# A change to a kernel

A Trainium2 kernel in Tile. Each change is traced through the code before it is run; then its result is given, and at the end why.

## The inputs

From the reference program:

~~~python
D_MODEL = 1024
BATCH = 1
SEQ = 512
DEPTH = 2
GRID_W = 64
CTX_LEN = 256
N_MIXERS = 2
N_MOD = 9
D_FF = 2816
GMLP_D_FF = 6 * D_MODEL
GMLP_HALF = GMLP_D_FF // 2
CHUNK = 128
GMLP_GROUPS = 8
HEAD_DIM = 128
N_HEADS = D_MODEL // HEAD_DIM
N_KV_HEADS = 2
Q_DIM = N_HEADS * HEAD_DIM
KV_DIM = N_KV_HEADS * HEAD_DIM
ROPE_THETA = 10000.0
Q_BLOCK = 128
LN_EPS = 1e-5
RMS_EPS = 1e-6
ALPHA = (2.0 * DEPTH) ** 0.25
BETA = (8.0 * DEPTH) ** -0.25
N_A = (DEPTH + 1) // 2
N_B = DEPTH // 2
kernel_name = "hybrid_gmlp_gqa_macaron_deepnorm_dit"
_drawn_inputs = setup_inputs
def setup_inputs(seed: int = 0) -> dict:
    key = jax.random.key(seed)
    ks = jax.random.split(key, 20)
    f32 = jnp.float32
    nrm = lambda k, shape, s: jax.random.normal(k, shape, f32) * s
    return {
        "x": nrm(ks[0], (BATCH, SEQ, D_MODEL), 1.0),
        "c": nrm(ks[1], (BATCH, D_MODEL), 1.0),
        "ctx": nrm(ks[2], (BATCH, CTX_LEN, D_MODEL), 1.0),
        "c_ctx": nrm(ks[3], (D_MODEL,), 1.0),
        "w_mod": nrm(ks[4], (DEPTH, D_MODEL, N_MOD * D_MODEL), D_MODEL ** -0.5),
        "b_mod": nrm(ks[5], (DEPTH, N_MOD * D_MODEL), 0.02),
        "ln_g": 1.0 + nrm(ks[6], (DEPTH, 3, D_MODEL), 0.02),
        "ln_b": nrm(ks[7], (DEPTH, 3, D_MODEL), 0.02),
        "ffn_w_in": nrm(ks[8], (DEPTH, 2, D_MODEL, 2 * D_FF), D_MODEL ** -0.5),
        "ffn_w_out": nrm(ks[9], (DEPTH, 2, D_FF, D_MODEL), BETA * D_FF ** -0.5),
        "gmlp_w_in": nrm(ks[10], (N_A, D_MODEL, GMLP_D_FF), D_MODEL ** -0.5),
        "gmlp_ln_g": 1.0 + nrm(ks[11], (N_A, GMLP_HALF), 0.02),
        "gmlp_ln_b": nrm(ks[12], (N_A, GMLP_HALF), 0.02),
        "gmlp_w_s": nrm(ks[13], (N_A, GMLP_GROUPS, CHUNK, CHUNK), CHUNK ** -0.5),
        "gmlp_b_s": 1.0 + nrm(ks[14], (N_A, GMLP_GROUPS, CHUNK), 0.02),
        "gmlp_w_out": nrm(ks[15], (N_A, GMLP_HALF, D_MODEL), BETA * GMLP_HALF ** -0.5),
        "attn_w_qkv": nrm(ks[16], (N_B, D_MODEL, Q_DIM + 2 * KV_DIM), D_MODEL ** -0.5),
        "attn_q_norm": 1.0 + nrm(ks[17], (N_B, HEAD_DIM), 0.02),
        "attn_k_norm": 1.0 + nrm(ks[18], (N_B, HEAD_DIM), 0.02),
        "attn_w_o": nrm(ks[19], (N_B, Q_DIM, D_MODEL), BETA * Q_DIM ** -0.5),
    }
def setup_inputs(seed=0):
    import zlib
    import numpy as np
    out = dict(_drawn_inputs(seed))
    spreads = {}
    factors = {'ctx': 6.167,
     'b_mod': 3.42,
     'gmlp_ln_g': 8.0,
     'gmlp_ln_b': 8.0,
     'gmlp_b_s': 8.0,
     'attn_q_norm': 8.0,
     'attn_k_norm': 8.0}
    for name, (base, spread) in spreads.items():
        noise = np.random.default_rng([zlib.crc32(name.encode()), seed]).standard_normal(out[name].shape)
        drawn = base * np.exp(spread * noise) if base else spread * noise
        out[name] = __import__('jax').numpy.asarray(drawn.astype(out[name].dtype))
    for name, factor in factors.items():
        out[name] = (out[name] * factor).astype(out[name].dtype)
    return out
~~~

## The kernel

This version passes the check below. Parts that the changes do not touch are left out, as marked.

~~~python
import concourse.bass as bass
import concourse.tile as tile
from concourse import bass_isa, mybir
from concourse.masks import make_identity
F32 = mybir.dt.float32
F32R = mybir.dt.float32r
AF = mybir.ActivationFunctionType
ALU = mybir.AluOpType
AX = mybir.AxisListType
P = 128
D = 1024
KD = D // P
LAT = 512
CTX = 256
NB_LAT = LAT // P
NB_CTX = CTX // P
NB = NB_LAT + NB_CTX
# ... lines 18 to 22 left out
GMLP_GROUPS = 8
HEAD_DIM = 128
N_HEADS = 8
N_KV = 2
GRID_W = 64
# ... lines 28 to 32 left out
class Backbone:
    def __init__(self, tc, io):
        self.tc, self.nc, self.io = tc, tc.nc, io
# ... lines 36 to 39 left out
            tc.tile_pool(name="main", bufs=1) as self.main,
# ... lines 41 to 45 left out
    def bank(self):
        return self.psum.tile([P, 512], F32, tag="ps", name="ps")
    def t3(self, *shape):
        return self.main.tile([P, *shape], F32, tag="t3", bufs=5, name="t3")
    def mid(self, *shape):
        return self.main.tile([P, *shape], F32R, tag="mid", bufs=4, name="mid")
    def raw(self, *shape):
        return self.main.tile([P, *shape], F32, tag="raw", bufs=4, name="raw")
    def sm(self, shape, name, bufs=4, dt=F32):
        if shape == [P]:
            name, bufs = "s512", 5
        elif shape == [2, P]:
            name, bufs = "s1024", 2
        return self.small.tile([P, *shape], dt, tag=name, name=name, bufs=bufs)
    def weight_order(self):
        io = self.io
# ... lines 62 to 79 left out
        for g in range(GMLP_GROUPS):
            for j in range(3 * g, 3 * g + 3):
                seq.append(wi[:, :, j * P : j * P + P])
            for j in range(3 * g, 3 * g + 3):
                seq.append(io["gmlp_w_out"][0][j * P : j * P + P, :])
        ffn(0, 1)
        ffn(1, 0)
        wq = io["attn_w_qkv"][0].rearrange("(k p) f -> p k f", p=P)
        for o in (1024, 0, 512):
            for q in range(4):
                seq.append(wq[:, 2 * q : 2 * q + 2, o : o + 512])
        for h in range(N_HEADS):
            seq.append(io["attn_w_o"][0][h * P : h * P + P, :])
        ffn(1, 1)
        self.wseq, self.wpos, self.wready = seq, 0, []
    def load_weight(self):
# ... lines 96 to 98 left out
        src = self.wseq[self.wpos]
        self.wpos += 1
        raw = self.raw(1024)
        dst = raw if len(src.shape) == 2 else raw[:, :].rearrange("p (a b) -> p a b", b=src.shape[2])
        nc.sync.dma_start(dst, src)
        w = self.main.tile([P, 2, 1024], F32R, tag="w", bufs=6, name="w")
        nc.scalar.copy(w[:, 0], raw)
        nc.vector.tensor_tensor(w[:, 1], raw, w[:, 0].bitcast(F32), ALU.subtract)
        self.wready.append(w)
    def next_weight(self):
        while len(self.wready) < PREFETCH + 1 and self.wpos < len(self.wseq):
# ... lines 110 to 116 stand in the diff
        nc, io = self.nc, self.io
        wm = io["w_mod"][l].rearrange("(k p) f -> p k f", p=P)
        is_gate = i % 3 == 2
        gate = None
        for half in range(2):
            o = i * D + half * 512
            acc = self.main.tile([P, 2, 512], F32, tag="acc", bufs=1, name="acc")
            if is_gate:
                nc.sync.dma_start(self.brow[0:1, :], io["b_mod"][l, o : o + 512].unsqueeze(0))
            for q in range(4):
                raw = self.raw(2, 512)
                nc.sync.dma_start(raw, wm[:, 2 * q : 2 * q + 2, o : o + 512])
                for kk in range(2):
                    k = 2 * q + kk
                    for c in range(nconds):
                        cs = self.cs[:, c * KD + k : c * KD + k + 1]
                        if k == 0 and not is_gate:
                            nc.vector.tensor_scalar(acc[:, c], raw[:, kk], cs, None, ALU.mult)
                        else:
                            prev = self.brow[:, :] if k == 0 else acc[:, c]
                            nc.vector.scalar_tensor_tensor(
                                acc[:, c], raw[:, kk], cs, prev, ALU.mult, ALU.add
                            )
                yield
            if is_gate:
                if gate is None:
                    gate = self.main.tile([P, 2, D], F32, tag="gate", bufs=1, name="gate")
# ... lines 144 to 148 left out
            else:
                for c in range(nconds):
                    bc = self.t3(512)
                    nc.gpsimd.partition_all_reduce(bc, acc[:, c], P, bass_isa.ReduceOp.add)
                    junk = self.sm([P], "junk", 2)
                    for kk in range(4):
                        j = i * KD + half * 4 + kk
                        nc.vector.scalar_tensor_tensor(
                            junk, bc[:, kk * P : kk * P + P], 1.0, self.ident, ALU.mult, ALU.mult,
                            accum_out=self.modT[l][:, c, j : j + 1],
# ... lines 159 to 166 left out
    def unit_gen(self):
        for sub in range(3 * DEPTH):
            l, i = sub // 3, 3 * (sub % 3)
            units = [(i, sub - 1), (i + 1, sub - 1), (i + 2, sub)]
# ... lines 171 to 175 left out
    def fill(self, n=1):
        for _ in range(n):
            next(self.filler, None)
# ... lines 179 to 182 left out
    def mod_vectors(self, l, i, nconds, prev):
        nc = self.nc
        A = self.sm([2, KD], "modA", 2)
        B = self.sm([2, KD], "modB", 2)
        shift = self.modT[l][:, 0:nconds, i * KD : (i + 1) * KD]
        scale = self.modT[l][:, 0:nconds, (i + 1) * KD : (i + 2) * KD]
        a, b = A[:, 0:nconds], B[:, 0:nconds]
        nc.vector.tensor_scalar(a, scale, 1.0, None, ALU.add)
        if prev is None:
            nc.vector.tensor_copy(b, shift)
        else:
            r = prev * KD
            bT = self.lnT[:, 1, r : r + KD].unsqueeze(1).to_broadcast([P, nconds, KD])
            gT = self.lnT[:, 0, r : r + KD].unsqueeze(1).to_broadcast([P, nconds, KD])
            nc.vector.tensor_tensor(b, a, bT, ALU.mult)
            nc.vector.tensor_tensor(b, b, shift, ALU.add)
            nc.vector.tensor_tensor(a, a, gT, ALU.mult)
        self.A, self.B = A, B
    def new_h(self):
        m = self.main
        self.hl = [m.tile([P, KD, LAT], F32R, tag="hA", bufs=2, name="hA") for _ in range(2)]
        self.hc = [m.tile([P, KD, CTX], F32R, tag="hB", bufs=2, name="hB") for _ in range(2)]
    def hblock(self, b):
        return (self.hl, b * P, 0) if b < NB_LAT else (self.hc, (b - NB_LAT) * P, 1)
    def make_h(self, b, halves=(0, 1)):
        nc = self.nc
        h, o, c = self.hblock(b)
        for half in halves:
# ... lines 211 to 219 stand in the diff
                s = slice(kk * P, kk * P + P)
                sc, bi = self.A[:, c, k : k + 1], self.B[:, c, k : k + 1]
                if kk % 2:
                    nc.scalar.activation(h32[:, s], ps[:, s], AF.Identity, bias=bi, scale=sc)
                else:
                    nc.vector.tensor_scalar(h32[:, s], ps[:, s], sc, bi, ALU.mult, ALU.add)
            hi = h[0][:, half * 4 : half * 4 + 4, o : o + P]
            lo = h[1][:, half * 4 : half * 4 + 4, o : o + P]
            src = h32[:, :].rearrange("p (k t) -> p k t", t=P)
            nc.scalar.copy(hi, src)
            nc.vector.tensor_tensor(lo, src, hi.bitcast(F32), ALU.subtract)
    def rstd(self, var, n, mul=None, eps=LN_EPS):
        nc = self.nc
        ve = self.sm([n], f"ve{n}")
        rs = self.sm([n], f"rs{n}")
        if mul is None:
            nc.vector.tensor_scalar(ve, var, eps, None, ALU.add)
        else:
# ... lines 238 to 258 stand in the diff
        nc.sync.dma_start(t, self.io[name][l, j].unsqueeze(0).to_broadcast([P, D]))
        if scale is not None:
            nc.scalar.mul(t, t, scale)
        return t
    def affine(self, l, j, blocks):
        nc = self.nc
        for name, op in (("ln_g", ALU.mult), ("ln_b", ALU.add)):
            row = self.ln_row(name, l, j, ALPHA)
            for b in range(blocks):
                for half in range(2):
                    s = slice(half * 512, half * 512 + 512)
                    nc.vector.tensor_tensor(self.z[b][:, s], self.z[b][:, s], row[:, s], op)
    def run_deferred(self):
# ... lines 272 to 296 stand in the diff
        for k in range(KD):
# ... lines 298 to 303 stand in the diff
        nc.scalar.copy(m[:, 0], t)
        nc.vector.tensor_tensor(m[:, 1], t, m[:, 0].bitcast(F32), ALU.subtract)
        return m
    def ffn(self, l, i, nblocks, fills, end):
        nc = self.nc
        ctx = nblocks > NB_LAT
        n = nblocks * P
        done = 0
        for ci, size in enumerate(FFN_CHUNKS):
            acts = []
            for f in range(size):
# ... lines 315 to 321 stand in the diff
                if ctx:
                    pc = self.bank()
                    self.in_proj(pc[:, 0:CTX], wg, self.hc)
                    self.in_proj(pc[:, CTX : 2 * CTX], wu, self.hc)
                    nc.scalar.activation(s[:, LAT:n], pc[:, 0:CTX], AF.Silu)
                    nc.vector.tensor_tensor(s[:, LAT:n], s[:, LAT:n], pc[:, CTX : 2 * CTX], ALU.mult)
                acts.append(self.act(self.split(s, n)))
                if done == 1:
                    self.run_deferred()
                self.fill(fills)
                done += 1
            if ci == 0:
# ... lines 334 to 347 stand in the diff
        nc, io = self.nc, self.io
        CC = GMLP_HALF // 512
# ... lines 350 to 367 stand in the diff
                nc.vector.bn_stats(vst[b][:, cc], v)
                nc.scalar.dma_start(spill[cc][b * P : b * P + P, :], v)
            if cc == 1:
                self.run_deferred()
            self.fill(fills)
        var = self.const.tile([P, NB], F32, name="v_var")
        mean = self.const.tile([P, NB], F32, name="v_mean")
        for b in range(NB):
            mv = self.sm([2], "mv")
# ... lines 377 to 379 left out
        rs = self.rstd(var, NB)
        nb = self.const.tile([P, NB], F32, name="v_nb")
        nc.vector.scalar_tensor_tensor(nb, mean, -1.0, rs, ALU.mult, ALU.mult)
        sg = [None]
        def group(g):
            wg = self.sm([P], "w_s", 2)
            nc.sync.dma_start(wg, io["gmlp_w_s"][0, g])
# ... lines 387 to 393 stand in the diff
            self.mm(ps[:, 0 : 2 * P], self.ones, wT, True, True)
            r = self.sm([P], "w_sR", 2)
            nc.vector.tensor_copy(r, ps[:, 0:P])
            nc.vector.tensor_tensor(r, r, ps[:, P : 2 * P], ALU.add)
            return wT, r, bs
        def normed(j):
            vr = self.t3(NB, P)
            src = spill[j // 4][:, (j % 4) * P : (j % 4) * P + P].rearrange("(b p) c -> p b c", p=P)
            nc.sync.dma_start(vr, src)
            for b in range(NB):
                nc.scalar.activation(
                    vr[:, b], vr[:, b], AF.Identity, bias=nb[:, b : b + 1], scale=rs[:, b : b + 1]
                )
            m = self.mid(2, NB, P)
# ... lines 408 to 419 stand in the diff
                    ps = self.bank()
                    for h in range(2):
                        b = 2 * bb + h
                        o = ps[:, h * 2 * P : (h + 1) * 2 * P]
                        self.mm(o, vn[:, 0, b], wT, True, False)
                        self.mm(o, vn[:, 1, b], wT, False, True)
                    mix.append(ps)
                wu = self.next_weight()
                pu, pc = self.bank(), self.bank()
                self.in_proj(pu, wu, self.hl)
                self.in_proj(pc[:, 0:CTX], wu, self.hc)
                base = self.sm([P], "base", 2)
                nc.vector.scalar_tensor_tensor(base, r, bch, bs, ALU.mult, ALU.add)
                S = self.t3(NB, P)
                bb3 = base[:, :].unsqueeze(1).to_broadcast([P, 2, P])
                for bb in range(NB // 2):
                    ph = mix[bb][:, :].rearrange("p (b s t) -> p b s t", s=2, t=P)
                    so = S[:, 2 * bb : 2 * bb + 2]
                    nc.vector.scalar_tensor_tensor(so, ph[:, :, 0], gch, bb3, ALU.mult, ALU.add)
                    nc.vector.scalar_tensor_tensor(so, ph[:, :, 1], gch, so, ALU.mult, ALU.add)
                u = self.t3(TOK)
                nc.scalar.activation(u[:, 0:LAT], pu, AF.Gelu)
# ... lines 442 to 474 stand in the diff
        cos = t[:, 0].unsqueeze(1).to_broadcast([P, nh, 64])
        sin = t[:, 1].unsqueeze(1).to_broadcast([P, nh, 64])
        x1, x2 = x[:, :, 0:64], x[:, :, 64:128]
        a, c = self.t3(nh, 64), self.t3(nh, 64)
        nc.vector.tensor_tensor(a, x2, sin, ALU.mult)
        nc.vector.tensor_tensor(c, x1, sin, ALU.mult)
        nc.vector.tensor_tensor(x1, x1, cos, ALU.mult)
        nc.vector.tensor_tensor(x1, x1, a, ALU.subtract)
        nc.vector.tensor_tensor(x2, x2, cos, ALU.mult)
# ... lines 484 to 616 stand in the diff
        make_identity(nc, self.ident)
        one = const.tile([P, 1], F32, name="one")
        nc.vector.memset(one, 1.0)
        self.ones = const.tile([P, P], F32R, name="ones")
        nc.scalar.copy(self.ones, one[:, :].to_broadcast([P, P]))
        self.mhalf = const.tile([P, 1], F32, name="mhalf")
# ... lines 623 to 625 left out
        self.cs = const.tile([P, 2 * KD], F32, name="cs")
        self.modT = [self.mod_tile(l) for l in range(DEPTH)]
        self.bmT = [const.tile([P, N_MOD * KD], F32, name=f"bmT{l}") for l in range(DEPTH)]
        self.lnT = const.tile([P, 2, DEPTH * 3 * KD], F32, name="lnT")
        self.sguT = const.tile([P, 48], F32, name="sguT")
        self.qk_gain = const.tile([P, 2, P], F32, name="qk_gain")
        self.rope_t = const.tile([P, NB_LAT, 2, 64], F32, name="rope_t")
        def columns(dst, srcs, func=None):
            rows = self.sm([P], "rows", 2)
            n = 0
            for s in srcs:
                m = s.shape[0]
# ... lines 638 to 644 stand in the diff
                nc.scalar.activation(dst, ps[:, 0:n], func)
        rowsof = lambda ap: ap.rearrange("(k p) -> k p", p=P)
        columns(self.cs, [rowsof(io["c"][0]), rowsof(io["c_ctx"])], AF.Silu)
        columns(self.bmT[0], [rowsof(io["b_mod"][0])])
        self.z = [self.main.tile([P, D], F32, tag="z", bufs=NB, name="z") for _ in range(NB)]
        self.start_mod()
        def rest():
            columns(self.bmT[1], [rowsof(io["b_mod"][1])])
            for t, name in enumerate(("ln_g", "ln_b")):
                columns(self.lnT[:, t], [rowsof(io[name].rearrange("l j d -> (l j d)"))])
            columns(self.sguT, [rowsof(io["gmlp_ln_g"][0]), rowsof(io["gmlp_ln_b"][0])])
            for t, name in enumerate(("attn_q_norm", "attn_k_norm")):
                nc.sync.dma_start(self.qk_gain[:, t], io[name].to_broadcast([P, P]))
            nc.sync.dma_start(self.rope_t, io["rope"].rearrange("(b p) s f -> p b s f", p=P))
        return rest
    def start_mod(self):
        nc, io = self.nc, self.io
        wm = io["w_mod"][0].rearrange("(k p) f -> p k f", p=P)
        cs = self.cs[:, :].rearrange("p (c k) -> p k c", k=KD)
        for half in range(2):
            if half == 0:
                order = [(0, 0), (1, 0)]
            else:
                order = [(0, 1), (1, 1)]
            for i, hf in order:
                o = i * D + hf * 512
                row = self.bank()
                for q in range(4):
                    raw = self.raw(2, 512)
                    nc.sync.dma_start(raw, wm[:, 2 * q : 2 * q + 2, o : o + 512])
                    for kk in range(2):
                        k = 2 * q + kk
                        self.mm(row[0:2, :], cs[:, k], raw[:, kk], k == 0, k == KD - 1)
                rs = self.t3(512)
# ... lines 679 to 687 stand in the diff
                    m,
                    ps[:, 0:8].rearrange("p (k c) -> p c k", c=2),
                    self.bmT[0][:, j : j + 4].unsqueeze(1).to_broadcast([P, 2, 4]),
                    ALU.add,
                )
            if half == 0:
                for b in range(NB_LAT):
                    nc.sync.dma_start(self.z[b], io["x"][0, b * P : b * P + P, :])
        for b in range(NB_CTX):
            nc.sync.dma_start(self.z[NB_LAT + b], io["ctx"][0, b * P : b * P + P, :])
    def body(self):
        nc, io = self.nc, self.io
# ... lines 700 to 705 stand in the diff
        self.new_h()
        for half in range(2):
            for b in range(NB):
                self.make_h(b, (half,))
        def premul():
            rest()
            for b in range(NB):
                nc.scalar.mul(self.z[b], self.z[b], ALPHA)
        self.deferred = [premul]
        plan = [
            (self.ffn, 0, 0, NB, 2),
            (self.gmlp, 0, 3, NB, 2),
            (self.ffn, 0, 6, NB, 2),
            (self.ffn, 1, 0, NB, 2),
            (self.attention, 1, 3, NB, 2),
            (self.ffn, 1, 6, NB_LAT, 2),
        ]
        for n, (f, l, i, blocks, fills) in enumerate(plan):
            self.sub = n
            nxt = plan[n + 1] if n + 1 < len(plan) else None
            end = End(self, l, i // 3, nxt)
            if f == self.ffn:
                f(l, i, blocks, fills, end)
            else:
                f(l, i, fills, end)
class End:
    def __init__(self, k, l, j, nxt):
        self.k, self.l, self.j, self.nxt = k, l, j, nxt
    def begin(self):
        k = self.k
        if self.nxt is None:
            self.g = k.ln_row("ln_g", self.l, self.j)
            self.b = k.ln_row("ln_b", self.l, self.j, tag="acc")
            return
        _, l, i, blocks, _ = self.nxt
# ... lines 741 to 759 stand in the diff
    Backbone(tc, io).run()
_INS = [
    "x", "c", "ctx", "c_ctx", "w_mod", "b_mod", "ln_g", "ln_b", "ffn_w_in", "ffn_w_out",
    "gmlp_w_in", "gmlp_ln_g", "gmlp_ln_b", "gmlp_w_s", "gmlp_b_s", "gmlp_w_out",
    "attn_w_qkv", "attn_q_norm", "attn_k_norm", "attn_w_o",
]
def rope_table():
    import numpy as np
    quarter = HEAD_DIM // 4
    freqs = (10000.0 ** (-np.arange(quarter, dtype=np.float32) / np.float32(quarter))).astype(np.float32)
    t = np.arange(LAT)
    rows, cols = (t // GRID_W).astype(np.float32), (t % GRID_W).astype(np.float32)
    ang = np.concatenate([rows[:, None] * freqs, cols[:, None] * freqs], axis=1)
    return np.ascontiguousarray(np.stack([np.cos(ang), np.sin(ang)], axis=1).astype(np.float32))
def kernel(**inputs):
# ... lines 775 to 778 left out
    arrays, io = {}, {}
    for name in _INS + ["rope"]:
        a = rope_table() if name == "rope" else np.ascontiguousarray(inputs[name])
        arrays[f"in_{name}_dram"] = a
        io[name] = nc.dram_tensor(
            f"in_{name}_dram", a.shape, mybir.dt.from_np(a.dtype), kind="ExternalInput"
        ).ap()
    io["out"] = nc.dram_tensor("out_0_dram", (1, LAT, D), F32, kind="ExternalOutput").ap()
# ... lines 787 to 790 left out
~~~

## The check

Each version is built for the chip and then run in the instruction-level simulator with its race detector on. The run must end, and the outputs must be finite and agree with the reference within bounds. A version can fail by a data race, a semaphore race, a deadlock, NaN or inf, wrong values, a read of memory that it has not written, or a refusal by the build. The simulator fills memory that was never written with NaN and refuses most reads of bytes that still belong to an earlier tile. Tile gives a tile its slot at its first write; tiles of one tag take their slots in the order in which the code first writes them, while other ready work may be reordered; a deadlock over slots is found when the kernel is built.

## Change 1, to the kernel above

~~~diff
--- before.py
+++ after.py
@@ -110,7 +110,10 @@
             self.load_weight()
         return self.wready.pop(0)
     def mm(self, out, lhsT, rhs, start, stop):
-        self.nc.tensor.matmul(out, lhsT, rhs, start=start, stop=stop)
+        self.tc.keep_in_program_order(self.nc.tensor.matmul(out, lhsT, rhs, start=start, stop=stop))
+    def tp(self, out, in_):
+        n = in_.shape[0]
+        self.tc.keep_in_program_order(self.nc.tensor.transpose(out, in_, self.ident[0:n, 0:n]))
     def mod_tile(self, l):
         return self.const.tile([P, 2, N_MOD * KD], F32, name=f"modT{l}")
     def mod_units(self, l, i, nconds):
@@ -211,9 +214,7 @@
             ps = self.bank()
             for kk in range(4):
                 k = half * 4 + kk
-                nc.tensor.transpose(
-                    ps[:, kk * P : kk * P + P], self.z[b][:, k * P : k * P + P], self.ident
-                )
+                self.tp(ps[:, kk * P : kk * P + P], self.z[b][:, k * P : k * P + P])
             h32 = self.t3(512)
             for kk in range(4):
                 k = half * 4 + kk
@@ -238,21 +239,16 @@
             nc.vector.tensor_scalar(ve, var, mul, eps, ALU.mult, ALU.add)
         nc.gpsimd.tensor_tensor(rs, ve, self.mhalf[:, 0:1].to_broadcast([P, n]), ALU.pow)
         return rs
-    def ln_stats(self, b):
-        nc = self.nc
-        st = self.sm([2, 6], "st")
-        for half in range(2):
-            nc.vector.bn_stats(st[:, half], self.z[b][:, half * 512 : half * 512 + 512])
+    def norm(self, b, st):
+        nc = self.nc
         mv = self.sm([2], "mv")
         nc.vector.bn_aggr(mv, st)
         rs = self.rstd(mv[:, 1:2], 1)
         nb = self.sm([1], "nb")
         nc.vector.scalar_tensor_tensor(nb, mv[:, 0:1], -1.0, rs, ALU.mult, ALU.mult)
-        return rs, nb
-    def norm(self, b):
-        nc = self.nc
-        rs, nb = self.ln_stats(b)
-        nc.scalar.activation(self.z[b], self.z[b], AF.Identity, bias=nb, scale=rs)
+        za, zb = self.z[b][:, 0:512], self.z[b][:, 512:1024]
+        nc.scalar.activation(za, za, AF.Identity, bias=nb, scale=rs)
+        nc.vector.tensor_scalar(zb, zb, rs, nb, ALU.mult, ALU.add)
     def ln_row(self, name, l, j, scale=None, tag="gb"):
         nc = self.nc
         t = self.main.tile([P, D], F32, tag=tag, bufs=1, name="ln_row")
@@ -272,25 +268,41 @@
         d, self.deferred = self.deferred, []
         for f in d:
             f()
-    def accumulate(self, b, acts, ws, gate, factor):
-        nc = self.nc
-        pss = [self.bank(), self.bank()]
+    def accumulate(self, b, acts, ws, gate, factor, last=False):
+        nc = self.nc
         n = len(acts)
-        for f, (act, w) in enumerate(zip(acts, ws)):
-            ahi, alo = act(b)
-            for half in range(2):
-                s = slice(half * 512, half * 512 + 512)
-                self.mm(pss[half], ahi, w[:, 0, s], f == 0, False)
-                self.mm(pss[half], ahi, w[:, 1, s], False, False)
-            for half in range(2):
-                s = slice(half * 512, half * 512 + 512)
-                self.mm(pss[half], alo, w[:, 0, s], False, f == n - 1)
         c = 0 if b < NB_LAT else 1
+        st = self.sm([2, 6], "st") if last else None
         for half in range(2):
             s = slice(half * 512, half * 512 + 512)
+            ps = self.bank()
+            for f, (act, w) in enumerate(zip(acts, ws)):
+                ahi, alo = act(b)
+                self.mm(ps, ahi, w[:, 0, s], f == 0, False)
+                self.mm(ps, ahi, w[:, 1, s], False, False)
+                self.mm(ps, alo, w[:, 0, s], False, f == n - 1)
             tmp = self.t3(512)
-            nc.vector.scalar_tensor_tensor(tmp, pss[half], factor, gate[:, c, s], ALU.mult, ALU.mult)
+            nc.vector.scalar_tensor_tensor(tmp, ps, factor, gate[:, c, s], ALU.mult, ALU.mult)
             nc.vector.tensor_tensor(self.z[b][:, s], self.z[b][:, s], tmp, ALU.add)
+            if last:
+                nc.vector.bn_stats(st[:, half], self.z[b][:, s])
+        return st
+    def out_proj(self, acts, ws, gate, factor, nblocks, end=None):
+        if end is None:
+            for b in range(nblocks):
+                self.accumulate(b, acts, ws, gate, factor)
+            return
+        end.begin()
+        for b in range(nblocks):
+            end.norm(b, self.accumulate(b, acts, ws, gate, factor, True))
+            if 0 < b <= NB_LAT:
+                end.make_h(b - 1)
+        if nblocks == NB_LAT:
+            end.make_h(NB_LAT - 1)
+        end.finish()
+    def hook(self):
+        if self.hooks:
+            self.hooks.pop(0)()
     def in_proj(self, out, w, h):
         whi = lambda k: w[:, 0, k * P : k * P + P]
         wlo = lambda k: w[:, 1, k * P : k * P + P]
@@ -298,6 +310,28 @@
             self.mm(out, whi(k), h[0][:, k, :], k == 0, False)
             self.mm(out, whi(k), h[1][:, k, :], False, False)
             self.mm(out, wlo(k), h[0][:, k, :], False, k == KD - 1)
+    def token_proj(self, blocks):
+        ws = [self.next_weight() for _ in range(4)]
+        banks = {b: self.bank() for b in blocks}
+        def part(q, b):
+            h, o, _ = self.hblock(b)
+            for kk in range(2):
+                k = 2 * q + kk
+                s = slice(kk * 512, kk * 512 + 512)
+                hh, hl = h[0][:, k, o : o + P], h[1][:, k, o : o + P]
+                self.mm(banks[b], hh, ws[q][:, 0, s], k == 0, False)
+                self.mm(banks[b], hh, ws[q][:, 1, s], False, False)
+                self.mm(banks[b], hl, ws[q][:, 0, s], False, k == KD - 1)
+        if self.hooks:
+            order = [blocks[:2], blocks[2:4], blocks[4:]]
+        else:
+            order = [blocks]
+        for group in order:
+            for q in range(4):
+                for b in group:
+                    part(q, b)
+            self.hook()
+        return [banks[b] for b in blocks]
     def split(self, t, n):
         nc = self.nc
         m = self.mid(2, n)
@@ -315,7 +349,9 @@
                 wg, wu = self.next_weight(), self.next_weight()
                 pg, pu = self.bank(), self.bank()
                 self.in_proj(pg, wg, self.hl)
+                self.hook()
                 self.in_proj(pu, wu, self.hl)
+                self.hook()
                 s = self.t3(n)
                 nc.scalar.activation(s[:, 0:LAT], pg, AF.Silu)
                 nc.vector.tensor_tensor(s[:, 0:LAT], s[:, 0:LAT], pu, ALU.mult)
@@ -334,14 +370,7 @@
                 self.need((l, i + 2))
             ws = [self.next_weight() for _ in range(size)]
             last = ci == len(FFN_CHUNKS) - 1
-            if last:
-                end.begin()
-            for b in range(nblocks):
-                self.accumulate(b, acts, ws, self.gates[(l, i + 2)], 0.5)
-                if last:
-                    end.block(b)
-            if last:
-                end.finish()
+            self.out_proj(acts, ws, self.gates[(l, i + 2)], 0.5, nblocks, end if last else None)
     def act(self, m):
         return lambda b: (m[:, 0, b * P : b * P + P], m[:, 1, b * P : b * P + P])
     def gmlp(self, l, i, fills, end):
@@ -350,18 +379,7 @@
         spill = [self.dram.tile([TOK, 512], F32, name=f"v_spill{cc}") for cc in range(CC)]
         vst = [self.const.tile([P, CC, 6], F32, name=f"vst{b}") for b in range(NB)]
         for cc in range(CC):
-            ws = [self.next_weight() for _ in range(4)]
-            banks = [self.bank() for _ in range(NB)]
-            for q in range(4):
-                for b in range(NB):
-                    h, o, _ = self.hblock(b)
-                    for kk in range(2):
-                        k = 2 * q + kk
-                        s = slice(kk * 512, kk * 512 + 512)
-                        hh, hl = h[0][:, k, o : o + P], h[1][:, k, o : o + P]
-                        self.mm(banks[b], hh, ws[q][:, 0, s], k == 0, False)
-                        self.mm(banks[b], hh, ws[q][:, 1, s], False, False)
-                        self.mm(banks[b], hl, ws[q][:, 0, s], False, k == KD - 1)
+            banks = self.token_proj(range(NB))
             for b in range(NB):
                 v = self.t3(512)
                 nc.scalar.activation(v, banks[b], AF.Gelu)
@@ -387,7 +405,7 @@
             bs = self.sm([P], "b_s", 2)
             nc.sync.dma_start(bs, io["gmlp_b_s"][0, g].unsqueeze(0).to_broadcast([P, P]))
             ps = self.bank()
-            nc.tensor.transpose(ps[:, 0:P], wg, self.ident)
+            self.tp(ps[:, 0:P], wg)
             wT = self.sm([2, P], "w_sT", 2, F32R)
             nc.scalar.copy(wT[:, 0], ps[:, 0:P])
             nc.vector.tensor_tensor(wT[:, 1], ps[:, 0:P], wT[:, 0].bitcast(F32), ALU.subtract)
@@ -408,12 +426,17 @@
             nc.scalar.copy(m[:, 0], vr)
             nc.vector.tensor_tensor(m[:, 1], vr, m[:, 0].bitcast(F32), ALU.subtract)
             return m
-        grp = group(0)
-        vn = normed(0)
+        grp = [group(0)]
+        vns = [normed(0)]
         for g in range(GMLP_GROUPS):
             acts = []
             for j in range(3 * g, 3 * g + 3):
-                wT, r, bs = grp
+                if j + 1 < 24:
+                    vns.append(normed(j + 1))
+                if j % 3 == 2 and g + 1 < GMLP_GROUPS:
+                    grp.append(group(g + 1))
+                vn = vns.pop(0)
+                wT, r, bs = grp[0]
                 gch, bch = self.sguT[:, j : j + 1], self.sguT[:, 24 + j : 25 + j]
                 mix = []
                 for bb in range(NB // 2):
@@ -442,33 +465,23 @@
                 nc.scalar.activation(u[:, LAT:TOK], pc[:, 0:CTX], AF.Gelu)
                 S2 = S[:, :, :].rearrange("p b t -> p (b t)")
                 nc.vector.tensor_tensor(u, u, S2, ALU.mult)
-                if j + 1 < 24:
-                    if (j + 1) % 3 == 0:
-                        grp = group(g + 1)
-                    vn = normed(j + 1)
                 acts.append(self.act(self.split(u, TOK)))
                 self.fill(fills)
+            grp.pop(0)
             if g == 0:
                 self.need((l, i + 2))
             ws = [self.next_weight() for _ in range(3)]
             last = g == GMLP_GROUPS - 1
-            if last:
-                end.begin()
-            for b in range(NB):
-                self.accumulate(b, acts, ws, self.gates[(l, i + 2)], 1.0)
-                if last:
-                    end.block(b)
-            if last:
-                end.finish()
-    def rms(self, ps, nh, gain, out):
+            self.out_proj(acts, ws, self.gates[(l, i + 2)], 1.0, NB, end if last else None)
+    def rms(self, x, nh, gain):
         nc = self.nc
         ss = self.sm([nh], f"ss{nh}")
         junk = self.sm([P], "junk", 2)
         for h in range(nh):
-            nc.scalar.activation(junk, ps[h], AF.Square, accum_out=ss[:, h : h + 1])
+            nc.scalar.activation(junk, x[:, h], AF.Square, accum_out=ss[:, h : h + 1])
         rs = self.rstd(ss, nh, mul=1.0 / HEAD_DIM, eps=RMS_EPS)
         for h in range(nh):
-            nc.vector.scalar_tensor_tensor(out[:, h], ps[h], rs[:, h : h + 1], gain, ALU.mult, ALU.mult)
+            nc.vector.scalar_tensor_tensor(x[:, h], x[:, h], rs[:, h : h + 1], gain, ALU.mult, ALU.mult)
     def rope(self, x, nh, b):
         nc = self.nc
         t = self.rope_t[:, b]
@@ -484,133 +497,150 @@
         nc.vector.tensor_tensor(x2, x2, c, ALU.add)
     def attention(self, l, i, fills, end):
         nc, io = self.nc, self.io
-        def project(blocks):
-            ws = [self.next_weight() for _ in range(4)]
-            banks = [self.bank() for _ in blocks]
-            for q in range(4):
-                for bk, b in zip(banks, blocks):
-                    h, o, _ = self.hblock(b)
-                    for kk in range(2):
-                        k = 2 * q + kk
-                        s = slice(kk * 512, kk * 512 + 512)
-                        hh, hl = h[0][:, k, o : o + P], h[1][:, k, o : o + P]
-                        self.mm(bk, hh, ws[q][:, 0, s], k == 0, False)
-                        self.mm(bk, hh, ws[q][:, 1, s], False, False)
-                        self.mm(bk, hl, ws[q][:, 0, s], False, k == KD - 1)
-            return banks
         kT = [self.mid(2, TOK) for _ in range(N_KV)]
         vv = [self.mid(2, NB, P) for _ in range(N_KV)]
         def transposed(src, dst):
             n = len(src)
             ps = self.bank()
             for x in range(n):
-                nc.tensor.transpose(ps[:, x * P : x * P + P], src[x], self.ident)
+                self.tp(ps[:, x * P : x * P + P], src[x])
             view = ps[:, 0 : n * P].rearrange("p (n t) -> p n t", t=P)
             nc.scalar.copy(dst[0], view)
             nc.vector.tensor_tensor(dst[1], view, dst[0].bitcast(F32), ALU.subtract)
-        banks = project(range(NB))
-        self.run_deferred()
+        banks = self.token_proj(range(NB))
+        ks = [self.t3(3, 256) for _ in range(2)]
         for b, ps in enumerate(banks):
-            k = self.sm([N_KV, P], "k_tok", 2)
-            self.rms([ps[:, h * P : h * P + P] for h in range(N_KV)], N_KV, self.qk_gain[:, 1], k)
+            nc.scalar.copy(ks[b // 3][:, b % 3], ps[:, 0:256])
             for h in range(N_KV):
                 pv = ps[:, 256 + h * P : 256 + h * P + P]
                 nc.scalar.copy(vv[h][:, 0, b], pv)
                 nc.vector.tensor_tensor(vv[h][:, 1, b], pv, vv[h][:, 0, b].bitcast(F32), ALU.subtract)
+        self.run_deferred()
+        self.fill(fills)
+        for b in range(NB):
+            k = ks[b // 3][:, b % 3].rearrange("p (h d) -> p h d", d=P)
+            self.rms(k, N_KV, self.qk_gain[:, 1])
             if b < NB_LAT:
                 self.rope(k, N_KV, b)
-            for h in range(N_KV):
+        qt = []
+        qview = lambda b, half: qt[half][:, b]
+        def q_proj(half):
+            tag, bufs = ("w", 6) if half else ("hB", 2)
+            qt.append(self.main.tile([P, NB_LAT, 4, P], F32, tag=tag, bufs=bufs, name="q_tok"))
+            for b, ps in enumerate(self.token_proj(range(NB_LAT))):
+                nc.scalar.copy(qview(b, half), ps[:, :].rearrange("p (h d) -> p h d", d=P))
+        def q_norm(half, b):
+            q = qview(b, half)
+            self.rms(q, 4, self.qk_gain[:, 0])
+            self.rope(q, 4, b)
+        def q_transposed(half, b):
+            q = qview(b, half)
+            s = slice(half * 4, half * 4 + 4)
+            transposed([q[:, h] for h in range(4)], [qT[t][:, s, b * P : b * P + P] for t in range(2)])
+        q_proj(0)
+        for b in range(NB_LAT):
+            q_norm(0, b)
+        self.fill(fills)
+        for x in range(N_KV):
+            for b0 in (0, 3):
                 transposed(
-                    [k[:, h]],
-                    [kT[h][:, t, b * P : b * P + P].rearrange("p (n t) -> p n t", n=1) for t in range(2)],
+                    [ks[b0 // 3][:, b, x * P : x * P + P] for b in range(3)],
+                    [
+                        kT[x][:, t, b0 * P : (b0 + 3) * P].rearrange("p (n t) -> p n t", t=P)
+                        for t in range(2)
+                    ],
                 )
+        q_proj(1)
         self.fill(fills)
-        qt = [self.main.tile([P, 2, N_HEADS, P], F32, tag="hB", bufs=2, name="q_tok") for _ in range(2)]
-        for half in range(2):
-            banks = project(range(NB_LAT))
-            for b, ps in enumerate(banks):
-                q = qt[b // 2][:, b % 2, half * 4 : half * 4 + 4]
-                self.rms([ps[:, h * P : h * P + P] for h in range(4)], 4, self.qk_gain[:, 0], q)
-                self.rope(q, 4, b)
-            self.fill(fills)
         qT = [self.main.tile([P, N_HEADS, LAT], F32R, tag="hA", bufs=2, name="qT") for _ in range(2)]
-        for half in range(2):
-            for b in range(NB_LAT):
-                s = slice(half * 4, half * 4 + 4)
-                q = qt[b // 2][:, b % 2]
+        for b in range(NB_LAT):
+            q_transposed(0, b)
+        scale = HEAD_DIM ** -0.5
+        def scores(h, b):
+            kv = h // 4
+            p = self.t3(2, 384)
+            sc = [self.bank(), self.bank()]
+            s = slice(b * P, b * P + P)
+            mx = self.sm([2], "mx")
+            for half in range(2):
+                c = slice(half * 384, half * 384 + 384)
+                o = sc[half][:, 0:384]
+                self.mm(o, qT[0][:, h, s], kT[kv][:, 0, c], True, False)
+                self.mm(o, qT[0][:, h, s], kT[kv][:, 1, c], False, False)
+                self.mm(o, qT[1][:, h, s], kT[kv][:, 0, c], False, True)
+                nc.vector.tensor_reduce(mx[:, half : half + 1], o, AX.X, ALU.max)
+            nm = self.sm([1], "nm")
+            nc.vector.tensor_scalar(nm, mx[:, 0:1], mx[:, 1:2], -scale, ALU.max, ALU.mult)
+            su = self.sm([2], "su")
+            for half in range(2):
+                nc.scalar.activation(
+                    p[:, half], sc[half][:, 0:384], AF.Exp, bias=nm, scale=scale,
+                    accum_out=su[:, half : half + 1],
+                )
+            ri = self.sm([1], "ri")
+            nc.vector.tensor_tensor(ri, su[:, 0:1], su[:, 1:2], ALU.add)
+            nc.vector.reciprocal(ri, ri)
+            nc.vector.tensor_scalar(p, p, ri, None, ALU.mult)
+            return p
+        def probs(p, b, pT):
+            o = slice((b % 2) * P, (b % 2) * P + P)
+            for half in range(2):
                 transposed(
-                    [q[:, h] for h in range(half * 4, half * 4 + 4)],
-                    [qT[t][:, s, b * P : b * P + P] for t in range(2)],
+                    [p[:, half, x * P : x * P + P] for x in range(3)],
+                    [pT[t][:, 3 * half : 3 * half + 3, o] for t in range(2)],
                 )
-        scale = HEAD_DIM ** -0.5
+        def values(h, pair, pT, o_t):
+            kv = h // 4
+            po = self.bank()[:, 0 : 2 * P]
+            for t in range(NB):
+                self.mm(po, vv[kv][:, 0, t], pT[0][:, t], t == 0, False)
+                self.mm(po, vv[kv][:, 0, t], pT[1][:, t], False, False)
+                self.mm(po, vv[kv][:, 1, t], pT[0][:, t], False, t == NB - 1)
+            s = slice(pair * 2 * P, (pair + 1) * 2 * P)
+            hi, lo = o_t[:, 0, h % 2, s], o_t[:, 1, h % 2, s]
+            nc.scalar.copy(hi, po)
+            nc.vector.tensor_tensor(lo, po, hi.bitcast(F32), ALU.subtract)
+        units = [(h, b) for h in range(N_HEADS) for b in range(NB_LAT)]
+        ahead = 2
+        p_of, later = {}, []
+        for u in range(ahead):
+            p_of[units[u]] = scores(*units[u])
         for kv in range(N_KV):
             acts = []
             for h in range(4 * kv, 4 * kv + 4):
                 if h % 2 == 0:
                     o_t = self.main.tile([P, 2, 2, LAT], F32R, tag="w", bufs=6, name="o_t")
-                for pair in range(2):
-                    pT = [
-                        self.main.tile([P, NB, 2 * P], F32R, tag="hB", bufs=2, name="pT") for _ in range(2)
-                    ]
-                    for b in (2 * pair, 2 * pair + 1):
-                        p = self.t3(2, 384)
-                        sc = [self.bank(), self.bank()]
-                        s = slice(b * P, b * P + P)
-                        mx = self.sm([2], "mx")
-                        for half in range(2):
-                            c = slice(half * 384, half * 384 + 384)
-                            o = sc[half][:, 0:384]
-                            self.mm(o, qT[0][:, h, s], kT[kv][:, 0, c], True, False)
-                            self.mm(o, qT[0][:, h, s], kT[kv][:, 1, c], False, False)
-                            self.mm(o, qT[1][:, h, s], kT[kv][:, 0, c], False, True)
-                            nc.vector.tensor_reduce(mx[:, half : half + 1], o, AX.X, ALU.max)
-                        nm = self.sm([1], "nm")
-                        nc.vector.tensor_tensor(nm, mx[:, 0:1], mx[:, 1:2], ALU.max)
-                        nc.vector.tensor_scalar(nm, nm, -scale, None, ALU.mult)
-                        su = self.sm([2], "su")
-                        for half in range(2):
-                            nc.scalar.activation(
-                                p[:, half], sc[half][:, 0:384], AF.Exp, bias=nm, scale=scale,
-                                accum_out=su[:, half : half + 1],
-                            )
-                        ri = self.sm([1], "ri")
-                        nc.vector.tensor_tensor(ri, su[:, 0:1], su[:, 1:2], ALU.add)
-                        nc.vector.reciprocal(ri, ri)
-                        nc.vector.tensor_scalar(p, p, ri, None, ALU.mult)
-                        o = slice((b % 2) * P, (b % 2) * P + P)
-                        for half in range(2):
-                            transposed(
-                                [p[:, half, x * P : x * P + P] for x in range(3)],
-                                [pT[t][:, 3 * half : 3 * half + 3, o] for t in range(2)],
-                            )
-                    po = self.bank()[:, 0 : 2 * P]
-                    for t in range(NB):
-                        self.mm(po, vv[kv][:, 0, t], pT[0][:, t], t == 0, False)
-                        self.mm(po, vv[kv][:, 0, t], pT[1][:, t], False, False)
-                        self.mm(po, vv[kv][:, 1, t], pT[0][:, t], False, t == NB - 1)
-                    s = slice(pair * 2 * P, (pair + 1) * 2 * P)
-                    hi, lo = o_t[:, 0, h % 2, s], o_t[:, 1, h % 2, s]
-                    nc.scalar.copy(hi, po)
-                    nc.vector.tensor_tensor(lo, po, hi.bitcast(F32), ALU.subtract)
-                    self.fill(fills)
+                for b in range(NB_LAT):
+                    n = h * NB_LAT + b
+                    if n < NB_LAT:
+                        q_norm(1, n)
+                    elif n < 2 * NB_LAT:
+                        q_transposed(1, n - NB_LAT)
+                    if n + ahead < len(units):
+                        p_of[units[n + ahead]] = scores(*units[n + ahead])
+                    if b % 2 == 0:
+                        pT = [
+                            self.main.tile([P, NB, 2 * P], F32R, tag="hB", bufs=2, name="pT") for _ in range(2)
+                        ]
+                    probs(p_of.pop((h, b)), b, pT)
+                    if later:
+                        later.pop(0)()
+                    if b % 2 == 1:
+                        later.append(lambda h=h, b=b, pT=pT, o_t=o_t: values(h, b // 2, pT, o_t))
+                    if b % 2 == 1:
+                        self.fill(fills)
                 acts.append(
                     lambda b, o_t=o_t, x=h % 2: (
                         o_t[:, 0, x, b * P : b * P + P],
                         o_t[:, 1, x, b * P : b * P + P],
                     )
                 )
+            later.pop(0)()
             if kv == 0:
                 self.need((l, i + 2))
             ws = [self.next_weight() for _ in range(4)]
             last = kv == N_KV - 1
-            if last:
-                end.begin()
-            for b in range(NB_LAT):
-                self.accumulate(b, acts, ws, self.gates[(l, i + 2)], 1.0)
-                if last:
-                    end.block(b)
-            if last:
-                end.finish()
+            self.out_proj(acts, ws, self.gates[(l, i + 2)], 1.0, NB_LAT, end if last else None)
     def setup(self):
         nc, io, const = self.nc, self.io, self.const
         self.ident = const.tile([P, P], F32, name="ident")
@@ -638,7 +668,7 @@
                 nc.sync.dma_start(rows[n : n + m, :], s)
                 n += m
             ps = self.bank()
-            nc.tensor.transpose(ps[:, 0:n], rows[0:n, :], self.ident[0:n, 0:n])
+            self.tp(ps[:, 0:n], rows[0:n, :])
             if func is None:
                 nc.vector.tensor_copy(dst, ps[:, 0:n])
             else:
@@ -679,9 +709,7 @@
                 nc.vector.tensor_copy(rs[0:2, :], row[0:2, :])
                 ps = self.bank()
                 for kk in range(4):
-                    nc.tensor.transpose(
-                        ps[:, 2 * kk : 2 * kk + 2], rs[0:2, kk * P : kk * P + P], self.ident[0:2, 0:2]
-                    )
+                    self.tp(ps[:, 2 * kk : 2 * kk + 2], rs[0:2, kk * P : kk * P + P])
                 j = i * KD + hf * 4
                 m = self.modT[0][:, :, j : j + 4]
                 nc.vector.tensor_tensor(
@@ -700,6 +728,7 @@
         self.weight_order()
         self.gates, self.mod_done, self.deferred = {}, set(), []
         self.sub = 0
+        self.hooks = []
         rest = self.setup()
         self.filler = self.unit_gen()
         self.mod_vectors(0, 0, 2, None)
@@ -741,19 +770,22 @@
         k.need((l, i), (l, i + 1))
         k.mod_vectors(l, i, 2 if blocks > NB_LAT else 1, self.l * 3 + self.j)
         k.new_h()
-    def block(self, b):
+    def norm(self, b, st):
         k = self.k
-        k.norm(b)
+        k.norm(b, st)
         if self.nxt is None:
             z = k.z[b]
             k.nc.vector.tensor_tensor(z, z, self.g, ALU.mult)
             k.nc.vector.tensor_tensor(z, z, self.b, ALU.add)
-            k.nc.sync.dma_start(k.io["out"][0, b * P : b * P + P, :], k.z[b])
-        else:
-            k.make_h(b)
+            k.nc.sync.dma_start(k.io["out"][0, b * P : b * P + P, :], z)
+    def make_h(self, b):
+        if self.nxt is not None:
+            self.k.make_h(b)
     def finish(self):
         k = self.k
         if self.nxt is not None:
+            if self.nxt[3] > NB_LAT:
+                k.hooks = [lambda b=b: k.make_h(b) for b in range(NB_LAT, NB)]
             n = NB if self.l == 0 else NB_LAT
             k.deferred = [lambda: k.affine(self.l, self.j, n)]
 def backbone(tc, io):
~~~

### Trace

1. Hunks in order.
 - `mm`/`tp`: each TensorE instruction is wrapped in `keep_in_program_order`; `tp` slices `ident[0:n, 0:n]`.
 - `make_h`: uses `tp` into a `ps` bank.
 - `norm`: takes `st`; ScalarE normalises columns 0:512 of z, VectorE 512:1024.
 - `accumulate`, `out_proj`: one bank per half, `bn_stats` on each half, `make_h` one block late, context blocks left to `hooks`.
 - `token_proj`: shared projection, grouped 2+2+2 when hooks wait.
 - `ffn`, `gmlp`: hook calls; `normed(j + 1)` and `group(g + 1)` move ahead of the mixing.
 - `rms`, `attention`: in-place on SBUF; `ks` in `t3`, `q_tok` in `hB` and `w`, scores two units ahead, values one unit late.
 - `setup`, `start_mod`, `body`, `End`: `tp`, `hooks = []`, split methods.

2. `tp` operands. `rows[0:n, :]` gives an n×n identity, `rs[0:2, ...]` gives 2×2, and `wg` and z blocks give 128×128. These are the identities of the removed calls. Nothing new is written.

3. Statistics. For `last`, `st` is [P,2,6]; half 0 writes `st[:, 0]` after z's first half has its add, and half 1 writes `st[:, 1]`. `bn_aggr` reads both. z·rs+nb on VectorE takes two fp32 `[P,1]` scalars, the form `make_h` uses. The two z halves are disjoint, and every z input is complete by then.

4. Are context blocks of h read before they are made? `finish` sets hooks for b=4 and 5 when `self.nxt[3] > NB_LAT`. In ffn, f=0: `in_proj(pg)`, hook makes block 4, `in_proj(pu)`, hook makes block 5, and only then does `in_proj(pc..., self.hc)` read `hc`. In `token_proj(range(6))`: group {0,1}, hook 4, group {2,3}, hook 5, group {4,5}. The third hook call finds an empty list. `hc` is fully written first.

5. Do the hooks see z after the deferred affine? Deferred work runs at `done == 1`, at `cc == 1`, or after attention's first `token_proj`. All come after both hooks. A and B are replaced only at the next `begin`. Blocks 0..3 are made by `if 0 < b <= NB_LAT` for six blocks; for four blocks, b=1..3 makes 0..2 and the extra line makes 3. The sixth sublayer gets no context hooks, and its `ctx` is false.

6. gmlp `mid`, 4 slots. First writes: vn0, vn1, act0, vn2, act1, vn3, act2. At vn3 the live tiles are vn2, act0, act1, plus vn3: four. act2 waits for vn2's mix matmuls, already issued on TensorE. Then act0, act1, act2, vn3 are live and `out_proj` frees three before vn4. The middle group repeats this; at j=23 there is no next vn. No cycle.

7. gmlp small tiles. `[P]` shapes share `s512`, 5 slots. At j=2: r, bs, then wg', bs', r' make five. `base` needs a sixth first write, yet wg' is released by its transpose, issued before. The next `junk` follows base's last read. `[2, P]` has 2 slots for wT and wT'; group g+2 comes only after `grp.pop(0)` and a full group. Closed.

8. Attention, K side. `ks` holds two `t3` slots of 768 floats, the size of existing `t3(TOK)`. `rope` takes two more: four, the last two short-lived. Each `ks[b // 3][:, b % 3]` is filled for b=0..5 with 256 columns; transposes take b0=0 and 3, three blocks each, covering kT columns 0:384 and 384:768.

9. Q side. `q_tok` half 0 in `hB` is written after the K/V projection, the last reader of `hc`. Half 1 in `w` is [4,4,128] floats, equal to a [2,1024] weight. It waits for weights whose matmuls are already issued. `q_norm(1, n)` runs at n=0..3 and `q_transposed(1, n-4)` at n=4..7. Head 4 is unit 16, whose scores are issued at n=14, after its qT columns exist. qT in `hA` is first written after `q_proj(1)`, the last reader of `hl`.

10. `w`, 6 slots, during kv=0: four output weights, two `o_t`; `q_tok` half 1 has gone after n=7, before `o_t` of head 2 is written at n=10. PREFETCH and lines 96–98 are left out. Any further prefetch waits for `out_proj`, as it could already, and `end.begin()` stays in the same position relative to it.

11. Can the late `values` deadlock? `hB` has 2 slots and one `pT` pair fills both. At n=2: `scores` of unit 4 (2 banks), `probs` transposes (2 banks), then `values` of pair 0. The copies out of the two transposed banks need the new `pT`, whose slots wait for `values`, later in program order. TensorE, kept in order, must pass the transposes first: they need only p and two banks, not `pT`. `values` needs the old `pT`, complete at n=1, and one bank. So at most five banks are involved, and `token_proj` with its six already fits. Then `values` finishes, the old pair frees and the waiting copies run on ScalarE and VectorE, whose ready work may be reordered. The cycle does not close. At n=30 the pattern is identical; the last pair is popped after the head loop.

12. p tiles: units n, n+1, n+2 occupy three `t3`, with `rope`'s two five at most; p(n) frees on transposes that need no later work. `out_proj` at kv=0 carries two p tiles plus `tmp`. Lambdas bind h, b, pT and o_t by default values, and `later` holds one at most.

13. Arithmetic. `nm = max(mx0, mx1)·(-scale)` equals the removed pair. One-bank accumulation starts with f==0 and stops with alo at f==n-1; each bank holds one group. In-place `rms` keeps its sum before overwriting x. The values agree.

14. Forecast: no fault follows from the printed lines. The riskiest access is the first write of a new `pT` before the old pair's `values`; it is closed by `probs` placing only `ps`-bank writes on TensorE ahead of `values`. The remaining doubt is the left-out PSUM buffer count and prefetch depth.

Verdict before the run: it passes the check (chance of passing: 85 in 100).

### Result

The version passed the check.

## Why change 1 passed

A near version deadlocked:

~~~text
DeadlockException: Deadlock detected!
Tile ln_row_21594 (needed by I-21595, InstDMACopy from kernel.py::255) is waiting for a slot of tag 'gb' of pool 'main' (bufs=1); all of that tag's slots are held by ln_row_21583.
Tile pT_19418 (needed by I-19424, InstTensorCopy from kernel.py::508) is waiting for a slot of tag 'hB' of pool 'main' (bufs=2); all of that tag's slots are held by q_tok_18924, q_tok_18925.
Tile acc_19953 (needed by I-19956, InstTensorScalarPtr from kernel.py::137) is waiting for a slot of tag 'acc' (without tag= or offset=, a tile's tag is its name) of pool 'main' (bufs=1); all of that tag's slots are held by acc_19736.
[cut]
~~~

From that version to this one:

~~~diff
--- before.py
+++ after.py
@@ -523,7 +523,9 @@
             if b < NB_LAT:
                 self.rope(k, N_KV, b)
-        qt = [self.main.tile([P, 2, N_HEADS, P], F32, tag="hB", bufs=2, name="q_tok") for _ in range(2)]
-        qview = lambda b, half: qt[b // 2][:, b % 2, half * 4 : half * 4 + 4]
+        qt = []
+        qview = lambda b, half: qt[half][:, b]
         def q_proj(half):
+            tag, bufs = ("w", 6) if half else ("hB", 2)
+            qt.append(self.main.tile([P, NB_LAT, 4, P], F32, tag=tag, bufs=bufs, name="q_tok"))
             for b, ps in enumerate(self.token_proj(range(NB_LAT))):
                 nc.scalar.copy(qview(b, half), ps[:, :].rearrange("p (h d) -> p h d", d=P))
~~~

The fragile place is tag `hB` with two slots, which must hold a pair of `pT` from unit n=0 on. The second half's transposes, `q_transposed(1, n - NB_LAT)`, run only at n=4 to 7.

The line that keeps this right is `tag, bufs = ("w", 6) if half else ("hB", 2)`. Half 0 alone sits in `hB` and is read last by `q_transposed(0, b)`, before any scores. Half 1 sits in `w`, so its late reads hold no `hB` slot.

In the near version `qview` was `qt[b // 2][:, b % 2, half * 4 : half * 4 + 4]`. Both `hB` tiles therefore carried both halves; the one with blocks 0 and 1 stayed live until n=5, the one with blocks 2 and 3 until n=7. The message says this: `pT_19418` waits for `hB`, held by `q_tok_18924, q_tok_18925`.

The code closes the cycle. At n=2 `values` reads the first `pT`. `keep_in_program_order` holds the transposes of n=4 to 7, which would release `q_tok`, behind it. The `gb` and `acc` waits are likely consequences, since the message is cut.

On a chip. No chip run of this version is shown, and a pass in the simulator leaves that open.

The trace in hindsight. Steps 9 and 10 decided it: half 0 in `hB`, half 1 in `w`, "gone after n=7". They never set those late reads against the first `pT` at n=0. Step 14 instead names the `pT` turnover before `values` as riskiest, a real risk that step 11 closes but not the one the near run exposes.

Step 11 is false in "At n=30 the pattern is identical": `n + ahead < len(units)` is 32 < 32, so n=30 issues no scores. The last are issued at n=29. The slip is harmless.

Step 10 rested on the left-out `PREFETCH` and steps 11 and 14 on the left-out PSUM count; the pass settles both doubts for the build.

To carry over. When transposes or other last reads are moved into a later software-pipelined loop, check for each source tile whether its tag is also needed by that loop's earlier iterations, and whether an engine kept in program order must consume the new tile before it reaches the old tile's last read.
